# A change to a kernel

A Trainium2 kernel in Tile for eight cores. Each change is traced through the code before it is run; then its result is given, and at the end why.

## The inputs

From the reference program:

~~~python
D_MODEL = 1024
BATCH = 1
SEQ = 512
DEPTH = 2
CHUNK = 64
MEM_LEN = 256
Q_BLOCK = 128
RMS_EPS = 1e-6
NEG_INF = -1e30
FOX_HEAD_DIM = 64
FOX_HEADS = (D_MODEL // 2) // FOX_HEAD_DIM
DIFF_QK_DIM = 64
DIFF_V_DIM = 2 * DIFF_QK_DIM
DIFF_HEADS = (D_MODEL // 2) // DIFF_V_DIM
ATTN_IN_WIDTH = 3 * FOX_HEADS * FOX_HEAD_DIM + FOX_HEADS + DIFF_HEADS * (4 * DIFF_QK_DIM + DIFF_V_DIM)
MLSTM_HEADS = 4
MLSTM_V_DIM = D_MODEL // MLSTM_HEADS
MLSTM_QK_DIM = MLSTM_V_DIM // 2
MLSTM_CONV = 4
MLSTM_IN_WIDTH = 2 * MLSTM_HEADS * MLSTM_QK_DIM + 2 * MLSTM_HEADS * MLSTM_V_DIM + 2 * MLSTM_HEADS
XATTN_HEADS = 4
XATTN_HEAD_DIM = D_MODEL // XATTN_HEADS
D_FF = 256 * math.ceil(8 * D_MODEL / 3 / 256)
FFN_CONV = 3
N_EVEN = (DEPTH + 1) // 2
N_ODD = DEPTH // 2
kernel_name = "fox_diff_mlstm_convffn_hybrid"
~~~

The reference program's inputs, by name, type and shape, before any split over the cores:

~~~text
x: bfloat16 [1, 512, 1024]
mem: bfloat16 [1, 256, 1024]
mix_norm: bfloat16 [2, 1024]
xattn_norm: bfloat16 [2, 1024]
mem_norm: bfloat16 [2, 1024]
ffn_norm: bfloat16 [2, 1024]
attn_w_in: bfloat16 [1, 1024, 3080]
attn_fox_bf: bfloat16 [1, 8]
diff_lq1: bfloat16 [1, 64]
diff_lk1: bfloat16 [1, 64]
diff_lq2: bfloat16 [1, 64]
diff_lk2: bfloat16 [1, 64]
diff_subln: bfloat16 [1, 128]
attn_w_out: bfloat16 [1, 1024, 1024]
mlstm_w_in: bfloat16 [1, 1024, 3080]
mlstm_conv_qk: bfloat16 [1, 4, 1024]
mlstm_b_i: bfloat16 [1, 4]
mlstm_b_f: bfloat16 [1, 4]
mlstm_head_norm: bfloat16 [1, 1024]
mlstm_w_out: bfloat16 [1, 1024, 1024]
xattn_wq: bfloat16 [2, 1024, 1024]
xattn_wkv: bfloat16 [2, 1024, 2048]
xattn_wo: bfloat16 [2, 1024, 1024]
ffn_w_up: bfloat16 [2, 1024, 5632]
ffn_conv_w: bfloat16 [2, 3, 5632]
ffn_conv_b: bfloat16 [2, 5632]
ffn_w_down: bfloat16 [2, 2816, 1024]
final_norm: bfloat16 [1024]
~~~

## The kernel

This version passes the check below. Lines that stand in the diff are not repeated here, as marked.

~~~python
import math
import numpy as np
import concourse.bass as bass
from concourse import mybir
BF = mybir.dt.bfloat16
F32 = mybir.dt.float32
HF = mybir.dt.float16
A = mybir.AluOpType
ACT = mybir.ActivationFunctionType
AX = mybir.AxisListType
G8 = [list(range(8))]
EPS = 1e-6
S = 512
KT = 8
NEG = -1e30
LAM0 = 0.8 - 0.6 * math.exp(0.0)
def input_shard_spec():
    return {"ffn_w_down": (None, ("core_a", "core_b", "hbm"), None)}
def kernel(tc, ins, outs):
    nc = tc.nc
    V, SC, PE, GP, SP = nc.vector, nc.scalar, nc.tensor, nc.gpsimd, nc.sync
    from contextlib import ExitStack
    es = ExitStack()
    with es:
        wp = es.enter_context(tc.sbuf_pool(name="wp", bufs=1))
        wb = es.enter_context(tc.sbuf_pool(name="wb", bufs=3))
        cp = es.enter_context(tc.sbuf_pool(name="cp", bufs=1))
        ap_ = es.enter_context(tc.sbuf_pool(name="acts", bufs=1))
        tp = es.enter_context(tc.sbuf_pool(name="tmp", bufs=2))
# ... lines 30 to 35 stand in the diff
        GP.memset(ident_f[:], 0.0)
        GP.affine_select(out=ident_f[:], in_=ident_f[:], compare_op=A.not_equal, fill=1.0, base=0,
                         pattern=[[-1, 128]], channel_multiplier=1)
        ident = cp.tile([128, 128], BF, name="ident")
        V.tensor_copy(ident[:], ident_f[:])
        ident_h = cp.tile([128, 128], HF, name="ident_h")
        V.tensor_copy(ident_h[:], ident_f[:])
# ... lines 43 to 49 stand in the diff
        V.memset(ones[:], 1.0)
        epsc = cp.tile([128, 1], F32, name="epsc")
        V.memset(epsc[:], EPS)
        l16c = cp.tile([128, 1], F32, name="l16c")
        V.memset(l16c[:], math.log(1.0 / 16))
        l08c = cp.tile([128, 1], F32, name="l08c")
        V.memset(l08c[:], math.log(1.0 - LAM0))
        le2c = cp.tile([128, 1], F32, name="le2c")
        V.memset(le2c[:], math.log(EPS / 2))
        maskF = cp.tile([128, 128], BF, name="maskF")
        GP.memset(maskF[:], 0.0)
        GP.affine_select(out=maskF[:], in_=maskF[:], compare_op=A.is_ge, fill=NEG, base=0,
                         pattern=[[-1, 128]], channel_multiplier=1)
        maskT = cp.tile([128, 128], F32, name="maskT")
        GP.memset(maskT[:], 0.0)
        GP.affine_select(out=maskT[:], in_=maskT[:], compare_op=A.is_ge, fill=NEG, base=0,
                         pattern=[[1, 128]], channel_multiplier=-1)
# ... lines 67 to 99 stand in the diff
        SP.dma_start(out=pack[77:81, :], in_=ins["mlstm_conv_qk"][0, :, bass.ds(512 + hid * 128, 128)])
        SP.dma_start(out=pack[81:82, :], in_=ins["mlstm_head_norm"][:, bass.ds(pid * 128, 128)])
        lamv = cp.tile([128, 4, 64], BF, name="lamv")
        for i, n in enumerate(["diff_lq1", "diff_lk1", "diff_lq2", "diff_lk2"]):
            SP.dma_start(out=lamv[:, i, :], in_=ins[n][0].partition_broadcast(128))
# ... lines 105 to 142 stand in the diff
        load_ffn(0)
        def rstd_small(ss, n, eng=V):
            r = tp.tile([128, 1], F32, name="rs", tag="rs", bufs=8)
# ... lines 146 to 151 stand in the diff
            junk = tp.tile([128, 1024], BF, name="junk", tag="T2", bufs=8)
            SC.activation(junk[:], xb[:, b, :], ACT.Square, accum_out=rss[:, b:b + 1])
            pt = ps([128, 8, 128], BF)
            for k in range(8):
                PE.transpose(pt[:, k, :], xb[:, b, k * 128:(k + 1) * 128], ident[:])
            V.tensor_copy(xT[:, :, b * 128:(b + 1) * 128], pt[:])
        SC.activation(rss[:], rss[:], ACT.Ln, scale=1.0 / 1024, bias=epsc[:])
        SC.activation(rss[:], rss[:], ACT.Exp, scale=-0.5)
        pk_ps = ps([128, 128], BF)
        PE.transpose(pk_ps[:], pack[:], ident[:])
# ... lines 162 to 171 stand in the diff
            z = tp.tile([128, S], F32, name="z", tag="T2", bufs=8)
            V.tensor_scalar(z[:], z_ps[:], bias_ap, None, A.add)
            az = tp.tile([128, S], F32, name="az", tag="T2", bufs=8)
            SC.activation(az[:], z_ps[:], ACT.Abs, bias=bias_ap)
            SC.activation(az[:], az[:], ACT.Exp, scale=-1.0)
            SC.activation(az[:], az[:], ACT.Ln, bias=1.0)
            V.scalar_tensor_tensor(z[:], z[:], 0.0, az[:], A.min, A.subtract)
            Fb = ap_.tile([128, S], F32, name="Fb", tag="Fb")
            V.tensor_tensor_scan(Fb[:], ones[:], z[:], 0.0, A.mult, A.add)
            return Fb
        def proj(lhs_fn, m=128, src=None):
            p = ps([128, S])
# ... lines 184 to 192 stand in the diff
            rcb = tp.tile([128, 128], F32, name="rcb", tag="jk")
            V.tensor_copy(rcb[:], rss[:, b:b + 1].to_broadcast([128, 128]))
# ... lines 195 to 207 stand in the diff
        SC.activation(lz[:], lz[:], ACT.Exp, scale=-1.0)
        SC.activation(lz[:], lz[:], ACT.Ln, bias=1.0)
        V.scalar_tensor_tensor(lz[:], zc[:], 0.0, lz[:], A.min, A.subtract)
        Fps = ps([1, S])
        for b in range(4):
            PE.matmul(Fps[:, b * 128:], lz[:, b:b + 1], tri[:, 0:S - b * 128], start=(b == 0), stop=(b == 3),
                      skip_group_check=True)
        Frow = ap_.tile([1, S], F32, name="Frow")
        SC.copy(Frow[:], Fps[:])
        qkT = []
        for j in range(2):
            p = ps([128, S])
# ... lines 220 to 251 stand in the diff
                PT = tp.tile([128, S], F32, name="PT", tag="T2", bufs=8)
                if h == 0:
# ... lines 254 to 263 stand in the diff
                inc = cc.remote_dma_broadcast_einops(out[:], inp[:], remote_sem=recv, **kw)
                cc.wait_inc(recv, inc, acquire=[out[:]])
        memT = ap_.tile([128, 8, 256], BF, name="memT")
        mss = cp.tile([128, 2], F32, name="mss")
        for b in range(2):
            junk = tp.tile([128, 1024], BF, name="junk", tag="T2", bufs=8)
            SC.activation(junk[:], mem[:, b, :], ACT.Square, accum_out=mss[:, b:b + 1])
            pt = ps([128, 8, 128], BF)
            for k in range(8):
                PE.transpose(pt[:, k, :], mem[:, b, k * 128:(k + 1) * 128], ident[:])
            V.tensor_copy(memT[:, :, b * 128:(b + 1) * 128], pt[:])
        SC.activation(mss[:], mss[:], ACT.Ln, scale=1.0 / 1024, bias=epsc[:])
        SC.activation(mss[:], mss[:], ACT.Exp, scale=-0.5)
        mps = ps([128, 256])
        for b in range(2):
            rcb = tp.tile([128, 128], F32, name="rcb", tag="jk")
            V.tensor_copy(rcb[:], mss[:, b:b + 1].to_broadcast([128, 128]))
            PE.matmul(mps[:, b * 128:(b + 1) * 128], rcb[:], ident_f[:], start=True, stop=True)
        mrb = tp.tile([128, 256], F32, name="mrb", tag="T1", bufs=8)
        SC.copy(mrb[:], mps[:])
        wkl = ap_.tile([128, 8, 128], BF, name="wkl")
# ... lines 285 to 313 stand in the diff
        wif1 = wp.tile([128, 8, 2], BF, name="wif1")
        wslice("mlstm_w_in", 0, 2048 + hid, 1, wif1[:, :, 0:1])
        wslice("mlstm_w_in", 0, 2052 + hid, 1, wif1[:, :, 1:2])
        wslice("mlstm_w_in", 0, hid * 128, 128, mw[:, :, 0:128])
        wslice("mlstm_w_in", 0, 512 + hid * 128, 128, mw[:, :, 128:256])
        wslice("mlstm_w_in", 0, 1024 + pid * 128, 128, mw[:, :, 256:384])
        wslice("mlstm_w_in", 0, 2056 + pid * 128, 128, mw[:, :, 384:512])
        wout1 = big("wout1", ins["mlstm_w_out"][0])
        xwq[1] = big("xwq1", ins["xattn_wq"][1])
        xwo[1] = big("xwo1", ins["xattn_wo"][1])
        load_ffn(1)
        xres = ap_.tile([128, 8, 64], F32, name="xres0", tag="xres", bufs=2)
        pt = ps([128, 8, 64], BF)
        for k in range(8):
            PE.transpose(pt[:, k, :], x_own[:, k * 128:(k + 1) * 128], ident[0:64, 0:64])
        V.tensor_copy(xres[:], pt[:])
        def bc(ap, n=64):
            return ap.unsqueeze(2).to_broadcast([128, 8, n])
        def newres(old, y_ps):
            r = ap_.tile([128, 8, 64], F32, name="xres", tag="xres", bufs=2)
            V.tensor_tensor(r[:], old[:], y_ps[:].rearrange("p (a b) -> p a b", a=8), A.add)
            return r
        def sumsq_rstd(xr, extra=None):
            sq = tp.tile([128, 8, 64], BF, name="sq", tag="T1", bufs=8)
            SC.activation(sq[:], xr[:], ACT.Square)
            p = ps([128, 64])
            for k in range(8):
                PE.matmul(p[:], ones[:, 0:128], sq[:, k, :], start=(k == 0), stop=(k == 7))
            rs = tp.tile([128, 64], F32, name="rsb", tag="rsb")
            SC.activation(rs[:], p[:], ACT.Ln, scale=1.0 / 1024, bias=epsc[:])
            SC.activation(rs[:], rs[:], ACT.Exp, scale=-0.5, bias=l16c[:] if extra else 0.0)
            return rs
        def rsb(rs):
            return rs[:].unsqueeze(1).to_broadcast([128, 8, 64])
        def normed(xr, gain, dt=HF):
            t = tp.tile([128, 8, 64], F32, name="tg", tag="T2", bufs=8)
            V.tensor_tensor(t[:], xr[:], bc(gain), A.mult)
            rs = sumsq_rstd(xr)
            o = tp.tile([128, 8, 64], dt, name="xn", tag="T1", bufs=8)
# ... lines 353 to 382 stand in the diff
            lg = ps([128, 2, 256])
            for hh in range(2):
# ... lines 385 to 391 stand in the diff
            P = tp.tile([128, 2, 256], F32, name="xP", tag="T2", bufs=8)
            Pn = tp.tile([128, 2, 256], HF, name="xPn", tag="T1", bufs=8)
            sm = tp.tile([128, 2], F32, name="sm2", tag="sm2")
            tps = ps([128, 2, 2, 128], HF)
            for hh in range(2):
                SC.activation(P[:, hh, :], lg[:, hh, :], ACT.Exp, bias=nm[:, hh:hh + 1], accum_out=sm[:, hh:hh + 1])
            V.reciprocal(sm[:], sm[:])
            for hh in range(2):
                V.tensor_scalar(Pn[:, hh, :], P[:, hh, :], sm[:, hh:hh + 1], None, A.mult)
                for mt in range(2):
                    PE.transpose(tps[:, hh, mt, :], Pn[:, hh, mt * 128:(mt + 1) * 128], ident_h[:])
            PT = tp.tile([128, 2, 2, 128], HF, name="xPT", tag="T1", bufs=8)
            SC.copy(PT[:, 0], tps[:, 0])
            V.tensor_copy(PT[:, 1], tps[:, 1])
            op = ps([128, 512])
            for h in range(4):
                g, hh = h // 2, h % 2
# ... lines 409 to 415 stand in the diff
            V.tensor_copy(xo[:, 4:8], op[:, 256:512].rearrange("p (a b) -> p a b", a=4))
            yp = ps([128, 512])
            for ot in range(8):
                for k in range(8):
                    PE.matmul(yp[:, ot * 64:(ot + 1) * 64], xwo[l][:, k, ot * 128:(ot + 1) * 128], xo[:, k, :],
                              start=(k == 0), stop=(k == 7))
            return newres(x1, yp)
        def gather_norm(xr, gain):
            xn = normed(xr, gain)
            every = ap_.tile([128, 8, 512], HF, name="every", tag="every")
            exchange(every, xn, repeat="R p k t -> S p R (k t)")
            return every
# ... lines 428 to 440 stand in the diff
                us = []
                for h in range(2):
# ... lines 443 to 456 stand in the diff
                for m in range(3):
                    n = 128 if m < 2 else 96
                    PE.matmul(p[:], wdn[l][0:n, m, ft * 128:(ft + 1) * 128], hT[0:n, m, :], start=(m == 0), stop=(m == 2))
                eng = SC.copy if ft % 2 else V.tensor_copy
                eng(send[:, :, ft, :], p[:].rearrange("p (s t) -> p s t", s=8))
            recv = ap_.tile([128, 8, 512], HF, name="recv", tag="every")
            exchange(recv, send, rearrange="R p S f t -> S p R (f t)")
            yp = ps([128, 512])
            for r in range(8):
                PE.matmul(yp[:], ident[:], recv[:, r, :], start=(r == 0), stop=(r == 7))
            return newres(xr, yp)
        pr = tp.tile([128, 2, 64], F32, name="lampr", tag="lampr")
        V.tensor_tensor(pr[:], lamv[:, 0::2, :], lamv[:, 1::2, :], A.mult)
        ls = tp.tile([128, 2], F32, name="lams", tag="lams")
        V.tensor_reduce(ls[:], pr[:], AX.X, A.add)
        SC.activation(ls[:], ls[:], ACT.Exp)
        lam_init = LAM0
        nlam = cp.tile([128, 1], F32, name="nlam")
        V.tensor_scalar(nlam[:], ls[:, 1:2], ls[:, 0:1], lam_init, A.subtract, A.subtract)
        orc = ap_.tile([128, 8, 2, 64], F32, name="orc", tag="orc")
        exchange(orc, oT, rearrange="R p h (S t) -> S p R h t")
        dd = tp.tile([128, 4, 64], F32, name="dd", tag="T1", bufs=8)
        V.scalar_tensor_tensor(dd[:], orc[:, 1::2, 1, :], nlam[:], orc[:, 0::2, 1, :], A.mult, A.add)
        dsq = tp.tile([128, 4, 64], BF, name="dsq", tag="T1", bufs=8)
        SC.activation(dsq[:], dd[:], ACT.Square)
        dps = ps([128, 256])
        PE.matmul(dps[:], ones[:, 0:128], dsq[:].rearrange("p a b -> p (a b)"), start=True, stop=True)
# ... lines 484 to 501 stand in the diff
        for j in range(2):
            GP.tensor_copy(wif[:, j], wif1[:, :, j:j + 1].to_broadcast([128, 8, 128]))
        ifb_f = cp.tile([128, 2], F32, name="ifb_f")
        V.tensor_copy(ifb_f[:], ifb[:])
        ev1 = gather_norm(x3, g_mix(1))
        xs1 = esrc(ev1)
        f_ps = proj(lambda k: wif[:, 1, k, :], src=xs1)
        Fb = logsig_cumsum(f_ps, ifb_f[:, 1:2], "m")
        i_ps = proj(lambda k: wif[:, 0, k, :], src=xs1)
        ub = ap_.tile([128, S], F32, name="ub", tag="qkT0")
        V.scalar_tensor_tensor(ub[:], i_ps[:], ifb_f[:, 0:1], Fb[:], A.add, A.subtract)
        Mb = ap_.tile([128, S], F32, name="Mb", tag="qkT1")
        V.tensor_tensor_scan(Mb[:], ones[:], ub[:], 0.0, A.mult, A.max)
        ucol = ap_.tile([128, 4], F32, name="ucol")
        for j in range(4):
            jk = tp.tile([128, 128], F32, name="jk", tag="jk")
            V.scalar_tensor_tensor(jk[:], ub[:, j * 128:(j + 1) * 128], 1.0, ident_f[:], A.mult, A.mult,
                                   accum_out=ucol[:, j:j + 1])
        dfl = ap_.tile([128, S], F32, name="dfl", tag="vv")
        V.tensor_tensor(dfl[:], Fb[:], Mb[:], A.add)
        SC.activation(dfl[:], dfl[:], ACT.Exp, scale=-2.0, bias=le2c[:])
        GP.tensor_scalar(dfl[:], dfl[:], 1e18, None, A.min)
        qk = []
        for j in range(2):
            p = proj(lambda k: mw[:, k, j * 128:(j + 1) * 128], src=xs1)
            a = tp.tile([128, S], F32, name="ca", tag="T2", bufs=8)
            w = lambda t: pk[:, 73 + 4 * j + t:74 + 4 * j + t]
            SC.activation(a[:], p[:], ACT.Copy, scale=w(3))
            for t in (2, 1, 0):
                d = 3 - t
                V.scalar_tensor_tensor(a[:, d:], p[:, 0:S - d], w(t), a[:, d:], A.mult, A.add)
            th = tp.tile([128, S], F32, name="th", tag="T2", bufs=8)
            SC.activation(th[:], a[:], ACT.Tanh, scale=0.5)
# ... lines 535 to 540 stand in the diff
        SC.copy(vT[:], p[:])
        p = ps([128, 4, 128], HF)
# ... lines 543 to 554 stand in the diff
        for j in range(4):
            t0 = j * 128
            sp_ = ps([128, S])
            PE.matmul(sp_[:, t0:], qk[1][:, t0:t0 + 128], qk[0][:, t0:], start=True, stop=True)
            E = tp.tile([128, S], F32, name="E", tag="T2", bufs=8)
            md = tp.tile([128, 128], F32, name="md", tag="jk")
            V.tensor_tensor(md[:], maskT[:], Mb[:, t0:t0 + 128], A.subtract)
            SC.activation(E[:, t0:t0 + 128], md[:], ACT.Exp, bias=ucol[:, j:j + 1])
            if j < 3:
                SC.activation(E[:, t0 + 128:], Mb[:, t0 + 128:], ACT.Exp, bias=ucol[:, j:j + 1], scale=-1.0)
            Aj = tp.tile([128, S], BF, name="Aj", tag="T1", bufs=8)
            V.scalar_tensor_tensor(Aj[:, t0:], sp_[:, t0:], qks, E[:, t0:], A.mult, A.mult)
            PE.matmul(num[:, t0:], mv[:, j, :], Aj[:, t0:], start=(j == 0), stop=(j == 3))
            PE.matmul(den[:, t0:], ones[:, 0:128], Aj[:, t0:], start=(j == 0), stop=(j == 3))
        snd = ap_.tile([128, 2, S], BF, name="snd", tag="oT")
        V.tensor_tensor(snd[:, 0, :], num[:], gate[:], A.mult)
        nsq = tp.tile([128, S], BF, name="nsq", tag="T1", bufs=8)
        SC.activation(nsq[:], num[:], ACT.Square)
        d1 = tp.tile([128, S], F32, name="d1", tag="T2", bufs=8)
        SC.activation(d1[:], den[:], ACT.Square, scale=math.sqrt(EPS / 2))
        V.tensor_tensor(d1[:], d1[:], dfl[:], A.max)
        s2 = ps([128, S])
        PE.matmul(s2[:], ones[:, 0:128], nsq[:], start=True, stop=True)
        V.scalar_tensor_tensor(snd[:, 1, :], s2[:], 1.0 / 256, d1[:], A.mult, A.add)
        orc1 = ap_.tile([128, 8, 2, 64], BF, name="orc1", tag="orc")
        exchange(orc1, snd, rearrange="R p h (S t) -> S p R h t")
        hrs = tp.tile([128, 4, 64], F32, name="hrs", tag="T1", bufs=8)
        V.tensor_tensor(hrs[:], orc1[:, 0::2, 1, :], orc1[:, 1::2, 1, :], A.add)
        SC.activation(hrs[:], hrs[:], ACT.Ln)
        SC.activation(hrs[:], hrs[:], ACT.Exp, scale=-0.5)
        hn = tp.tile([128, 4, 2, 64], HF, name="hn", tag="T1", bufs=8)
        for j in range(2):
            V.tensor_tensor(hn[:, :, j, :], orc1[:, j::2, 0, :], hrs[:], A.mult)
        ksrc = [((lambda ot, r=r: wout1[:, r, ot * 128:(ot + 1) * 128]), hn[:, r // 2, r % 2, :]) for r in range(8)]
        x4 = token_local(1, x3, ksrc)
        x5 = ffn(1, x4)
        xf = normed(x5, g_fin)
        pt = ps([64, 8, 128], HF)
        for k in range(8):
            PE.transpose(pt[:, k, :], xf[:, k, :], ident_h[:])
        fo = ap_.tile([64, 1024], BF, name="fo")
        V.tensor_copy(fo[:, 0:512], pt[:, 0:4, :].rearrange("p a b -> p (a b)"))
        SC.copy(fo[:, 512:1024], pt[:, 4:8, :].rearrange("p a b -> p (a b)"))
        fe = wb.tile([64, 8, 1024], BF, name="fe", tag="wbig")
        exchange(fe, fo, repeat="R p f -> S p R f")
        SP.dma_start(out=outs[0][0].rearrange("(r p) f -> p r f", r=8), in_=fe[:])
~~~

## The check

Each version is built for the chip and then run in the instruction-level simulator with its race detector on. The run must end, and the outputs must be finite and agree with the reference within bounds. A version can fail by a data race, a semaphore race, a deadlock, NaN or inf, wrong values, a read of memory that it has not written, or a refusal by the build. The simulator fills memory that was never written with NaN and refuses most reads of bytes that still belong to an earlier tile. Tile gives a tile its slot at its first write; tiles of one tag take their slots in the order in which the code first writes them, while other ready work may be reordered; a deadlock over slots is found when the kernel is built.

## Change 1, to the kernel above

~~~diff
--- before.py
+++ after.py
@@ -30,6 +30,8 @@
         pp = es.enter_context(tc.psum_pool(name="ps", bufs=8))
         pid = nc.partition_id(engines=[mybir.EngineType.SP, mybir.EngineType.Activation, mybir.EngineType.Pool])
         hid = pid // 2
+        par = pid % 2
+        SC.preload_act_table_set("natural_log_exp_and_others")
         def ps(shape, dt=F32):
             return pp.tile(shape, dt, name="ps", tag="ps")
         ident_f = cp.tile([128, 128], F32, name="ident_f")
@@ -43,7 +45,7 @@
         onesr = cp.tile([1, 128], F32, name="onesr")
         V.memset(onesr[:], 1.0)
         tri = cp.tile([128, 512], F32, name="tri")
-        GP.memset(tri[:], -8.0)
+        GP.memset(tri[:], -1.0)
         GP.affine_select(out=tri[:], in_=tri[:], compare_op=A.is_ge, fill=0.0, base=0,
                          pattern=[[1, 512]], channel_multiplier=-1)
         ones = cp.tile([128, 512], BF, name="ones")
@@ -67,33 +69,38 @@
         maskD = cp.tile([128, 128], BF, name="maskD")
         V.memset(maskD[:], 0.0)
         V.memset(maskD[0:64, 64:128], NEG)
+        gpk = cp.tile([8, 128], BF, name="gpk")
+        SP.dma_start(out=gpk[:], in_=ins["mix_norm"][0].rearrange("(k p) -> k p", p=128))
         xb = ap_.tile([128, 4, 1024], BF, name="xb", tag="send")
         for b in range(4):
             SP.dma_start(out=xb[:, b, :], in_=ins["x"][0, b * 128:(b + 1) * 128, :])
         def wslice(name, l, col, n, tile_ap, eng=SP):
             eng.dma_start(out=tile_ap, in_=ins[name][l, :, bass.ds(col, n)].rearrange("(k p) c -> p k c", p=128))
         win = wp.tile([128, 8, 449], BF, name="win", tag="win")
-        wslice("attn_w_in", 0, 1536 + pid, 1, win[:, :, 448:449])
-        wslice("attn_w_in", 0, pid * 64, 64, win[:, :, 0:64])
-        wslice("attn_w_in", 0, 1544 + pid * 64, 64, win[:, :, 64:128])
-        wslice("attn_w_in", 0, 512 + pid * 64, 64, win[:, :, 128:192])
-        wslice("attn_w_in", 0, 2056 + pid * 64, 64, win[:, :, 192:256])
-        wslice("attn_w_in", 0, 1024 + pid * 64, 64, win[:, :, 256:320])
-        wslice("attn_w_in", 0, 2568 + hid * 128, 128, win[:, :, 320:448])
+        for col, n, at in ((1536 + pid, 1, 448), (1024 + pid * 64, 64, 256), (2568 + hid * 128, 128, 320),
+                           (pid * 64, 64, 0), (1544 + pid * 64, 64, 64), (512 + pid * 64, 64, 128),
+                           (2056 + pid * 64, 64, 192)):
+            wslice("attn_w_in", 0, col, n, win[:, :, at:at + n], eng=SC)
         wht = wb.tile([128, 2, 8, 449], HF, name="wht", tag="wbig")
         wkh = wb.tile([128, 2, 8, 256], HF, name="wkh", tag="wbig")
         whh, whlo = wht[:, 0], wht[:, 1].bitcast(BF)
         whl = [whh, whlo]
         foxb = cp.tile([128, 1], BF, name="foxb")
         SP.dma_start(out=foxb[:], in_=ins["attn_fox_bf"][0, bass.ds(pid, 1)].partition_broadcast(128))
-        x_own = ap_.tile([64, 1024], BF, name="x_own", tag="fo")
-        SP.dma_start(out=x_own[:], in_=ins["x"][0, bass.ds(pid * 64, 64), :])
         mem = ap_.tile([128, 2, 1024], BF, name="mem", tag="hT")
         SP.dma_start(out=mem[:], in_=ins["mem"][0].rearrange("(b p) d -> p b d", p=128))
         pack = cp.tile([128, 128], BF, name="pack")
         V.memset(pack[:], 0.0)
-        for i, n in enumerate(["mix_norm", "xattn_norm", "mem_norm", "ffn_norm"]):
+        for i, n in enumerate(["mix_norm", "mem_norm", "xattn_norm", "ffn_norm"]):
             SP.dma_start(out=pack[16 * i:16 * i + 16, :], in_=ins[n].rearrange("l (k p) -> (l k) p", p=128))
+        wkv = []
+        for l in range(2):
+            t = wp.tile([128, 8, 256], BF, name=f"wkv{l}")
+            wslice("xattn_wkv", l, pid * 128, 128, t[:, :, 0:128])
+            wslice("xattn_wkv", l, 1024 + pid * 128, 128, t[:, :, 128:256])
+            wkv.append(t)
+        x_own = ap_.tile([64, 1024], BF, name="x_own", tag="fo")
+        SP.dma_start(out=x_own[:], in_=ins["x"][0, bass.ds(pid * 64, 64), :])
         SP.dma_start(out=pack[64:72, :], in_=ins["final_norm"].rearrange("(k p) -> k p", p=128))
         SP.dma_start(out=pack[72:73, :], in_=ins["diff_subln"][:, :])
         SP.dma_start(out=pack[73:77, :], in_=ins["mlstm_conv_qk"][0, :, bass.ds(hid * 128, 128)])
@@ -105,38 +112,23 @@
         ifb = cp.tile([128, 2], BF, name="ifb")
         SP.dma_start(out=ifb[:, 0:1], in_=ins["mlstm_b_i"][0, bass.ds(hid, 1)].partition_broadcast(128))
         SP.dma_start(out=ifb[:, 1:2], in_=ins["mlstm_b_f"][0, bass.ds(hid, 1)].partition_broadcast(128))
-        wkv = []
+        cpk = cp.tile([16, 384], BF, name="cpk")
+        V.memset(cpk[:], 0.0)
         for l in range(2):
-            t = wp.tile([128, 8, 256], BF, name=f"wkv{l}")
-            wslice("xattn_wkv", l, pid * 128, 128, t[:, :, 0:128])
-            wslice("xattn_wkv", l, 1024 + pid * 128, 128, t[:, :, 128:256])
-            wkv.append(t)
+            for h in range(2):
+                c = h * 2816 + pid * 352
+                SP.dma_start(out=cpk[8 * l + 3 * h:8 * l + 3 * h + 3, 0:352], in_=ins["ffn_conv_w"][l, :, bass.ds(c, 352)])
+                SP.dma_start(out=cpk[8 * l + 6 + h:8 * l + 7 + h, 0:352], in_=ins["ffn_conv_b"][l:l + 1, bass.ds(c, 352)])
         def big(name, src):
             t = wb.tile([128, 8, 1024], BF, name=name, tag="wbig")
             SP.dma_start(out=t[:], in_=src.rearrange("(k p) c -> p k c", p=128))
             return t
-        wo_fox = wb.tile([128, 8, 1024], BF, name="wo_fox", tag="wbig")
-        SP.dma_start(out=wo_fox[0:64], in_=ins["attn_w_out"][0, 0:512, :].rearrange("(k p) c -> p k c", p=64))
-        wo_diff = wp.tile([128, 4, 1024], BF, name="wo_diff")
-        SP.dma_start(out=wo_diff[:], in_=ins["attn_w_out"][0, 512:1024, :].rearrange("(k p) c -> p k c", p=128))
-        xwq, xwo, wup, wdn, cw, cb = [None, None], [None, None], [None, None], [None, None], [None, None], [None, None]
+        wo0 = big("wo0", ins["attn_w_out"][0])
+        xwq, xwo, wup, wdn = [None, None], [None, None], [None, None], [None, None]
         def load_ffn(l):
             wup[l] = wp.tile([128, 8, 704], BF, name=f"wup{l}", tag="wup")
             wslice("ffn_w_up", l, pid * 352, 352, wup[l][:, :, 0:352])
             wslice("ffn_w_up", l, 2816 + pid * 352, 352, wup[l][:, :, 352:704])
-            cw[l] = cp.tile([128, 2, 3, 3], BF, name=f"cw{l}")
-            cb[l] = cp.tile([128, 2, 3], BF, name=f"cb{l}")
-            V.memset(cw[l][:], 0.0)
-            V.memset(cb[l][:], 0.0)
-            for h in range(2):
-                for m in range(3):
-                    n = 128 if m < 2 else 96
-                    SP.dma_start(out=cw[l][0:n, h, m, :],
-                                 in_=ins["ffn_conv_w"][l, :, bass.ds(h * 2816 + pid * 352 + m * 128, n)].rearrange("t p -> p t"),
-                                 allow_slow_non_contiguous=True)
-                    SP.dma_start(out=cb[l][0:n, h, m:m + 1],
-                                 in_=ins["ffn_conv_b"][l, bass.ds(h * 2816 + pid * 352 + m * 128, n)].unsqueeze(1),
-                                 allow_slow_non_contiguous=True)
             wdn[l] = wp.tile([128, 3, 1024], BF, name=f"wdn{l}", tag="wdnn")
             SP.dma_start(out=wdn[l][:, 0:2, :], in_=ins["ffn_w_down"][l, 0:256, :].rearrange("(k p) c -> p k c", p=128))
             SP.dma_start(out=wdn[l][0:96, 2, :], in_=ins["ffn_w_down"][l, 256:352, :])
@@ -146,6 +138,13 @@
             SC.activation(r[:], ss, ACT.Ln, scale=1.0 / n, bias=epsc[:])
             SC.activation(r[:], r[:], ACT.Exp, scale=-0.5)
             return r
+        g0_ps = ps([128, 8], BF)
+        PE.transpose(g0_ps[:], gpk[:], ident[0:8, 0:8])
+        g0 = cp.tile([128, 8], F32, name="g0")
+        V.tensor_copy(g0[:], g0_ps[:])
+        for k in range(8):
+            SC.activation(whh[:, k, :], win[:, k, :], ACT.Copy, scale=g0[:, k:k + 1])
+            V.scalar_tensor_tensor(whlo[:, k, :], win[:, k, :], g0[:, k:k + 1], whh[:, k, :], A.mult, A.subtract)
         xT = ap_.tile([128, 8, 512], BF, name="xT", tag="every")
         rss = cp.tile([128, 4], F32, name="rss")
         for b in range(4):
@@ -162,10 +161,15 @@
         pk = cp.tile([128, 128], F32, name="pk")
         V.tensor_copy(pk[:], pk_ps[:])
         g_mix = lambda l: pk[:, 8 * l:8 * l + 8]
-        g_xat = lambda l: pk[:, 16 + 8 * l:24 + 8 * l]
-        g_mem = lambda l: pk[:, 32 + 8 * l:40 + 8 * l]
+        g_mem = lambda l: pk[:, 16 + 8 * l:24 + 8 * l]
+        g_xat = lambda l: pk[:, 32 + 8 * l:40 + 8 * l]
         g_ffn = lambda l: pk[:, 48 + 8 * l:56 + 8 * l]
         g_fin = pk[:, 64:72]
+        cw_ps = ps([128, 3, 16], BF)
+        for m in range(3):
+            PE.transpose(cw_ps[:, m, :], cpk[:, m * 128:(m + 1) * 128], ident[0:16, 0:16])
+        cwf = cp.tile([128, 3, 16], F32, name="cwf")
+        V.tensor_copy(cwf[:], cw_ps[:])
         foxb_f = cp.tile([128, 1], F32, name="foxb_f")
         V.tensor_copy(foxb_f[:], foxb[:])
         def logsig_cumsum(z_ps, bias_ap, tagp):
@@ -184,9 +188,6 @@
             for k in range(8):
                 PE.matmul(p[0:m, :], lhs_fn(k), src(k), start=(k == 0), stop=(k == 7))
             return p
-        for k in range(8):
-            V.tensor_scalar(whh[:, k, :], win[:, k, :], g_mix(0)[:, k:k + 1], None, A.mult)
-            V.scalar_tensor_tensor(whlo[:, k, :], win[:, k, :], g_mix(0)[:, k:k + 1], whh[:, k, :], A.mult, A.subtract)
         hl = [(e, k) for e in range(2) for k in range(8)]
         rps = ps([128, S])
         for b in range(4):
@@ -195,13 +196,15 @@
             PE.matmul(rps[:, b * 128:(b + 1) * 128], rcb[:], ident_f[:], start=True, stop=True)
         rb = tp.tile([128, S], F32, name="rb", tag="T2", bufs=8)
         SC.copy(rb[:], rps[:])
-        vv = ap_.tile([128, 4, 192], F32, name="vv")
+        vv = ap_.tile([128, 4, 256], F32, name="vv")
+        GP.memset(vv[:, :, 0:128], 0.0)
         zc = cp.tile([128, 4], F32, name="zc")
         for b in range(4):
             p = ps([128, 193])
             for i, (e, k) in enumerate(hl):
                 PE.matmul(p[:], xT[:, k, b * 128:(b + 1) * 128], whl[e][:, k, 256:449], start=(i == 0), stop=(i == 15))
-            SC.activation(vv[:, b, :], p[:, 0:192], ACT.Copy, scale=rss[:, b:b + 1])
+            SC.activation(vv[:, b, bass.ds(par * 64, 64)], p[:, 0:64], ACT.Copy, scale=rss[:, b:b + 1])
+            SC.activation(vv[:, b, 128:256], p[:, 64:192], ACT.Copy, scale=rss[:, b:b + 1])
             V.tensor_scalar(zc[:, b:b + 1], p[:, 192:193], rss[:, b:b + 1], foxb_f[:], A.mult, A.add)
         lz = cp.tile([128, 4], F32, name="lz")
         SC.activation(lz[:], zc[:], ACT.Abs)
@@ -220,32 +223,37 @@
             for i, (e, k) in enumerate(hl):
                 PE.matmul(p[:], whl[e][:, k, j * 128:(j + 1) * 128], xT[:, k, :], start=(i == 0), stop=(i == 15))
             t = ap_.tile([128, S], F32, name=f"qkT{j}")
-            V.tensor_tensor(t[:], p[:], rb[:], A.mult)
+            V.scalar_tensor_tensor(t[:], p[:], 1.0 if j else 0.125, rb[:], A.mult, A.mult)
             qkT.append(t)
         qT, kT = qkT
-        oT = ap_.tile([128, 2, S], F32, name="oT", tag="oT")
-        GP.memset(oT[64:128, 0, :], 0.0)
-        for h in range(2):
-            po = 64 * h
-            msk = maskD if h else maskF
-            dv0, dvn = (64, 128) if h else (0, 64)
-            op = ps([128, S])
-            for i in range(4):
-                n = (i + 1) * 128
+        def attention():
+            oT = ap_.tile([128, 2, S], F32, name="oT", tag="oT")
+            steps = [(i, h) for i in (3, 2, 1, 0) for h in (0, 1)]
+            ops = [ps([128, S]), ps([128, S])]
+            sps, Ps, PTs = {}, {}, {}
+            def logits(i, h):
+                po, n = 64 * h, (i + 1) * 128
                 sp_ = ps([128, S])
                 PE.matmul(sp_[:, 0:n], qT[po:po + 64, i * 128:n], kT[po:po + 64, 0:n], start=True, stop=False)
                 if h == 0:
                     PE.matmul(sp_[:, 0:n], onesr[:], Frow[:, 0:n], start=False, stop=False)
-                PE.matmul(sp_[:, i * 128:n], ident[:], msk[:], start=False, stop=True)
+                PE.matmul(sp_[:, i * 128:n], ident[:], (maskD if h else maskF)[:], start=False, stop=True)
+                sps[i, h] = sp_
+            def softmax(i, h):
+                n = (i + 1) * 128
+                sp_ = sps.pop((i, h))
                 nm = tp.tile([128, 1], F32, name="nm", tag="nm", bufs=4)
                 P = tp.tile([128, S], F32, name="P", tag="T2", bufs=8)
                 sm = tp.tile([128, 1], F32, name="sm", tag="sm", bufs=4)
                 V.tensor_reduce(nm[:], sp_[:, 0:n], AX.X, A.max, negate=True)
-                V.tensor_scalar(nm[:], nm[:], 0.125, None, A.mult)
-                SC.activation(P[:, 0:n], sp_[:, 0:n], ACT.Exp, bias=nm[:], scale=0.125, accum_out=sm[:])
+                SC.activation(P[:, 0:n], sp_[:, 0:n], ACT.Exp, bias=nm[:], accum_out=sm[:])
                 V.reciprocal(sm[:], sm[:])
                 dg = tp.tile([128, 128], F32, name="dg", tag="dg")
                 V.tensor_scalar(dg[:], ident_f[:], sm[:], None, A.mult)
+                Ps[i, h] = (P, dg)
+            def transp(i, h):
+                n = (i + 1) * 128
+                P, dg = Ps.pop((i, h))
                 tps = ps([128, S])
                 for j in range(i + 1):
                     PE.matmul(tps[:, j * 128:(j + 1) * 128], P[:, j * 128:(j + 1) * 128], dg[:], start=True, stop=True)
@@ -254,10 +262,26 @@
                     SC.copy(PT[:, 0:n], tps[:, 0:n])
                 else:
                     V.tensor_copy(PT[:, 0:n], tps[:, 0:n])
+                PTs[i, h] = PT
+            def pv(i, h):
+                PT = PTs.pop((i, h))
                 for j in range(i + 1):
-                    PE.matmul(op[0:dvn, i * 128:n], vv[:, j, dv0:dv0 + dvn], PT[:, j * 128:(j + 1) * 128],
-                              start=(j == 0), stop=(j == i))
-            SC.copy(oT[0:dvn, h, :], op[0:dvn, :])
+                    PE.matmul(ops[h][:, i * 128:(i + 1) * 128], vv[:, j, h * 128:(h + 1) * 128],
+                              PT[:, j * 128:(j + 1) * 128], start=(j == 0), stop=(j == i))
+            with tc.manual_schedule(engines={mybir.EngineType.PE}):
+                for st in steps[:3]:
+                    logits(*st)
+                for n, st in enumerate(steps):
+                    softmax(*st)
+                    transp(*st)
+                    if n:
+                        pv(*steps[n - 1])
+                    if n + 3 < 8:
+                        logits(*steps[n + 3])
+                pv(*steps[-1])
+            SC.copy(oT[:, 0, :], ops[0][:])
+            V.tensor_copy(oT[:, 1, :], ops[1][:])
+            return oT
         def exchange(out, inp, **kw):
             with tc.collective(replica_groups=G8, shared_outs=[out[:]], sems=1) as cc:
                 (recv,) = cc.sems
@@ -285,29 +309,36 @@
         for l in range(2):
             for k in range(8):
                 g = g_mem(l)[:, k:k + 1]
-                V.tensor_scalar(wkh[:, l, k, :], wkv[l][:, k, :], g, None, A.mult)
+                GP.tensor_scalar(wkh[:, l, k, :], wkv[l][:, k, :], g, None, A.mult)
                 if l == 0:
                     V.scalar_tensor_tensor(wkl[:, k, :], wkv[l][:, k, 0:128], g, wkh[:, l, k, 0:128], A.mult, A.subtract)
         kvs = []
         for l in range(2):
-            send_k = tp.tile([128, 256], F32 if l == 0 else HF, name="ksend", tag="ksend", bufs=2)
-            send_v = tp.tile([128, 256], HF, name="vsend", tag="vsend", bufs=2)
+            if l == 0:
+                send = tp.tile([128, 384], F32, name="kvsend", tag="kvsend", bufs=2)
+                send_k, send_v = send[:, 0:256], send[:, 256:384].bitcast(HF)
+            else:
+                send = tp.tile([128, 512], HF, name="kvsend1", tag="kvsend", bufs=2)
+                send_k, send_v = send[:, 0:256], send[:, 256:512]
             p = ps([128, 256])
             lhs = [wkh[:, l, k, 0:128] for k in range(8)] + ([wkl[:, k, :] for k in range(8)] if l == 0 else [])
             for i, w in enumerate(lhs):
                 PE.matmul(p[:], w, memT[:, i % 8, :], start=(i == 0), stop=(i == len(lhs) - 1))
-            V.tensor_tensor(send_k[:], p[:], mrb[:], A.mult)
+            V.tensor_tensor(send_k, p[:], mrb[:], A.mult)
             p = ps([128, 2, 128])
             for mt in range(2):
                 for k in range(8):
                     PE.matmul(p[:, mt, :], memT[:, k, mt * 128:(mt + 1) * 128], wkh[:, l, k, 128:256],
                               start=(k == 0), stop=(k == 7))
                 SC.activation(send_v[:, mt * 128:(mt + 1) * 128], p[:, mt, :], ACT.Copy, scale=mss[:, mt:mt + 1])
-            kK = ap_.tile([128, 8, 256], F32 if l == 0 else HF, name=f"kK{l}")
-            kV = ap_.tile([128, 8, 256], HF, name=f"kV{l}")
-            exchange(kK, send_k, repeat="R p f -> S p R f")
-            exchange(kV, send_v, repeat="R p f -> S p R f")
-            kvs.append((kK, kV))
+            kv = ap_.tile([128, 8, 384 if l == 0 else 512], F32 if l == 0 else HF, name=f"kv{l}")
+            exchange(kv, send, repeat="R p f -> S p R f")
+            if l == 0:
+                kvs.append((lambda r, kv=kv: kv[:, r, 0:256],
+                            lambda r, a, b, kv=kv: kv[:, r, 256:384].bitcast(HF)[:, a:b]))
+            else:
+                kvs.append((lambda r, kv=kv: kv[:, r, 0:256], lambda r, a, b, kv=kv: kv[:, r, 256 + a:256 + b]))
+        oT = attention()
         xwq[0] = big("xwq0", ins["xattn_wq"][0])
         xwo[0] = big("xwo0", ins["xattn_wo"][0])
         mw = wp.tile([128, 8, 512], BF, name="mw", tag="win")
@@ -353,30 +384,37 @@
             V.tensor_tensor(o[:], t[:], rsb(rs), A.mult)
             return o
         def token_local(l, xr, ksrc):
-            yp = ps([128, 512])
-            for ot in range(8):
-                for i, (lf, rhs) in enumerate(ksrc):
-                    PE.matmul(yp[:, ot * 64:(ot + 1) * 64], lf(ot), rhs, start=(i == 0), stop=(i == len(ksrc) - 1))
-            x1 = newres(xr, yp)
-            ts = []
+            yps = [ps([128, 4, 64]), ps([128, 4, 64])]
+            for i, (lf, rhs) in enumerate(ksrc):
+                for ot in range(8):
+                    PE.matmul(yps[ot // 4][:, ot % 4, :], lf(ot), rhs, start=(i == 0 and ot % 4 == 0),
+                              stop=(i == len(ksrc) - 1), skip_group_check=True)
+            x1 = ap_.tile([128, 8, 64], F32, name="xres", tag="xres", bufs=2)
             t = tp.tile([128, 8, 64], HF, name="tq", tag="T1", bufs=8)
+            ts = [t]
             if l == 0:
                 tf = tp.tile([128, 8, 64], F32, name="tqf", tag="T2", bufs=8)
-                V.tensor_tensor(tf[:], x1[:], bc(g_xat(l)), A.mult)
-                SC.copy(t[:], tf[:])
                 tl = tp.tile([128, 8, 64], BF, name="tql", tag="T1", bufs=8)
-                V.tensor_tensor(tl[:], tf[:], t[:], A.subtract)
-                ts = [t, tl]
-            else:
-                V.tensor_tensor(t[:], x1[:], bc(g_xat(l)), A.mult)
-                ts = [t]
+                ts.append(tl)
+            for c in range(2):
+                sl = slice(4 * c, 4 * c + 4)
+                V.tensor_tensor(x1[:, sl], xr[:, sl], yps[c][:], A.add)
+                V.tensor_tensor((tf if l == 0 else t)[:, sl], x1[:, sl], g_xat(l)[:, sl].unsqueeze(2).to_broadcast([128, 4, 64]), A.mult)
+                if l == 0:
+                    SC.copy(t[:, sl], tf[:, sl])
+            if l == 0:
+                for c in range(2):
+                    sl = slice(4 * c, 4 * c + 4)
+                    V.tensor_tensor(tl[:, sl], tf[:, sl], t[:, sl], A.subtract)
             rs = sumsq_rstd(x1, 1.0 / 16)
             qp = ps([128, 512])
-            for ot in range(8):
-                for k in range(8):
-                    for t in ts:
-                        PE.matmul(qp[:, ot * 64:(ot + 1) * 64], xwq[l][:, k, ot * 128:(ot + 1) * 128], t[:, k, :],
-                                  start=(k == 0 and t is ts[0]), stop=(k == 7 and t is ts[-1]))
+            for c in range(2):
+                for t in ts:
+                    for k in range(4 * c, 4 * c + 4):
+                        for ot in range(8):
+                            PE.matmul(qp[:, ot * 64:(ot + 1) * 64], xwq[l][:, k, ot * 128:(ot + 1) * 128], t[:, k, :],
+                                      start=(k == 0 and ot == 0 and t is ts[0]), stop=(k == 7 and t is ts[-1]),
+                                      skip_group_check=True)
             xq = tp.tile([128, 8, 64], F32 if l == 0 else HF, name="xq", tag="T2", bufs=8)
             V.tensor_tensor(xq[:], qp[:].rearrange("p (a b) -> p a b", a=8), rsb(rs), A.mult)
             kK, kV = kvs[l]
@@ -385,7 +423,7 @@
                 for g in range(2):
                     h = g * 2 + hh
                     for dt in range(2):
-                        PE.matmul(lg[g * 64:(g + 1) * 64, hh, :], xq[:, h * 2 + dt, :], kK[:, h * 2 + dt, :],
+                        PE.matmul(lg[g * 64:(g + 1) * 64, hh, :], xq[:, h * 2 + dt, :], kK(h * 2 + dt),
                                   start=(dt == 0), stop=(dt == 1))
             nm = tp.tile([128, 2], F32, name="nm2", tag="nm2")
             V.tensor_reduce(nm[:], lg[:], AX.X, A.max, negate=True)
@@ -409,7 +447,7 @@
                 for dt in range(2):
                     r = h * 2 + dt
                     for mt in range(2):
-                        PE.matmul(op[:, r * 64:(r + 1) * 64], kV[:, r, mt * 128:(mt + 1) * 128],
+                        PE.matmul(op[:, r * 64:(r + 1) * 64], kV(r, mt * 128, (mt + 1) * 128),
                                   PT[:, hh, mt, g * 64:(g + 1) * 64], start=(mt == 0), stop=(mt == 1))
             xo = tp.tile([128, 8, 64], HF, name="xo", tag="T1", bufs=8)
             SC.copy(xo[:, 0:4], op[:, 0:256].rearrange("p (a b) -> p a b", a=4))
@@ -428,13 +466,12 @@
         def esrc(every):
             v = every[:].rearrange("p r (k t) -> p r k t", k=8)
             return lambda k: v[:, :, k, :]
+        def ln_table(after):
+            with tc.issue_after(after.ins):
+                SC.preload_act_table_set("natural_log_exp_and_others")
         def ffn(l, xr):
             every = gather_norm(xr, g_ffn(l))
             src = esrc(every)
-            cwf = tp.tile([128, 2, 3, 3], F32, name="cwf", tag="cwf")
-            V.tensor_copy(cwf[:], cw[l][:])
-            cbf = tp.tile([128, 2, 3], F32, name="cbf", tag="cbf")
-            V.tensor_copy(cbf[:], cb[l][:])
             hT = ap_.tile([128, 3, S], HF, name="hT", tag="hT")
             for m in range(3):
                 n = 128 if m < 2 else 96
@@ -443,14 +480,15 @@
                     c0 = h * 352 + m * 128
                     p = proj(lambda k: wup[l][:, k, c0:c0 + n], m=n, src=src)
                     a = tp.tile([128, S], F32, name="ca", tag="T2", bufs=8)
-                    w = lambda t: cwf[0:n, h, m, t:t + 1]
-                    SC.activation(a[0:n, :], p[0:n, :], ACT.Identity, bias=cbf[0:n, h, m:m + 1], scale=w(2))
+                    w = lambda t: cwf[0:n, m, 8 * l + 3 * h + t:8 * l + 3 * h + t + 1]
+                    SC.activation(a[0:n, :], p[0:n, :], ACT.Identity, bias=cwf[0:n, m, 8 * l + 6 + h:8 * l + 7 + h], scale=w(2))
                     V.scalar_tensor_tensor(a[0:n, 1:], p[0:n, 0:S - 1], w(1), a[0:n, 1:], A.mult, A.add)
                     V.scalar_tensor_tensor(a[0:n, 2:], p[0:n, 0:S - 2], w(0), a[0:n, 2:], A.mult, A.add)
                     us.append(a)
                 gl = tp.tile([128, S], F32, name="gl", tag="T2", bufs=8)
-                SC.activation(gl[0:n, :], us[0][0:n, :], ACT.Gelu_apprx_tanh)
+                last = SC.activation(gl[0:n, :], us[0][0:n, :], ACT.Gelu_apprx_tanh)
                 V.tensor_tensor(hT[0:n, m, :], gl[0:n, :], us[1][0:n, :], A.mult)
+            ln_table(last)
             send = ap_.tile([128, 8, 8, 64], HF, name="send", tag="send")
             for ft in range(8):
                 p = ps([128, S])
@@ -484,18 +522,20 @@
         drs = tp.tile([128, 4, 64], F32, name="drs", tag="T1", bufs=8)
         SC.activation(drs[:], dps[:].rearrange("p (a b) -> p a b", a=4), ACT.Ln, scale=1.0 / 128, bias=epsc[:])
         SC.activation(drs[:], drs[:], ACT.Exp, scale=-0.5, bias=l08c[:])
-        fh = tp.tile([64, 8, 64], HF, name="fh", tag="T1", bufs=8)
-        SC.copy(fh[:], orc[0:64, :, 0, :])
-        fl = tp.tile([64, 8, 64], BF, name="fl", tag="T1", bufs=8)
-        V.tensor_tensor(fl[:], orc[0:64, :, 0, :], fh[:], A.subtract)
+        ff = tp.tile([128, 4, 64], F32, name="ff", tag="T1", bufs=8)
+        fh = tp.tile([128, 4, 64], HF, name="fh", tag="T1", bufs=8)
+        fl = tp.tile([128, 4, 64], BF, name="fl", tag="T1", bufs=8)
+        GP.tensor_tensor(ff[:], orc[:, 0::2, 0, :], orc[:, 1::2, 0, :], A.add)
+        GP.tensor_copy(fh[:], ff[:])
+        GP.tensor_tensor(fl[:], ff[:], fh[:], A.subtract)
         dnf = tp.tile([128, 4, 64], F32, name="dnf", tag="T1", bufs=8)
         V.scalar_tensor_tensor(dnf[:], dd[:], pk[:, 72:73], drs[:], A.mult, A.mult)
         dn = tp.tile([128, 4, 64], HF, name="dn", tag="T1", bufs=8)
         V.tensor_copy(dn[:], dnf[:])
         dl = tp.tile([128, 4, 64], BF, name="dl", tag="T1", bufs=8)
         V.tensor_tensor(dl[:], dnf[:], dn[:], A.subtract)
-        ksrc = [((lambda ot, r=r: wo_fox[0:64, r, ot * 128:(ot + 1) * 128]), f[:, r, :]) for r in range(8) for f in (fh, fl)]
-        ksrc += [((lambda ot, r=r: wo_diff[:, r, ot * 128:(ot + 1) * 128]), d[:, r, :]) for r in range(4) for d in (dn, dl)]
+        ksrc = [((lambda ot, r=r: wo0[:, r, ot * 128:(ot + 1) * 128]), f[:, r % 4, :])
+                for r in range(8) for f in ((fh, fl) if r < 4 else (dn, dl))]
         x2 = token_local(0, xres, ksrc)
         x3 = ffn(0, x2)
         wif = wp.tile([128, 2, 8, 128], BF, name="wif", tag="wif")
@@ -535,6 +575,13 @@
             o = ap_.tile([128, S], HF, name=f"mqk{j}")
             V.scalar_tensor_tensor(o[:], th[:], 1.0, a[:], A.add, A.mult)
             qk.append(o)
+        og_ps = proj(lambda k: mw[:, k, 384:512], src=xs1)
+        gate = ap_.tile([128, S], F32, name="gate")
+        last = SC.activation(gate[:], og_ps[:], ACT.Tanh, scale=0.5)
+        hg = cp.tile([128, 1], F32, name="hg")
+        V.tensor_scalar(hg[:], pk[:, 81:82], 0.5, None, A.mult)
+        V.tensor_scalar(gate[:], gate[:], 1.0, hg[:], A.add, A.mult)
+        ln_table(last)
         mv = ap_.tile([128, 4, 128], HF, name="mv", tag="wkl")
         p = proj(lambda k: mw[:, k, 256:384], src=xs1)
         vT = tp.tile([128, S], HF, name="vT", tag="T1", bufs=8)
@@ -543,12 +590,6 @@
         for b in range(4):
             PE.transpose(p[:, b, :], vT[:, b * 128:(b + 1) * 128], ident_h[:])
         SC.copy(mv[:], p[:])
-        og_ps = proj(lambda k: mw[:, k, 384:512], src=xs1)
-        gate = ap_.tile([128, S], F32, name="gate")
-        SC.activation(gate[:], og_ps[:], ACT.Tanh, scale=0.5)
-        hg = cp.tile([128, 1], F32, name="hg")
-        V.tensor_scalar(hg[:], pk[:, 81:82], 0.5, None, A.mult)
-        V.tensor_scalar(gate[:], gate[:], 1.0, hg[:], A.add, A.mult)
         num = ps([128, S])
         den = ps([128, S])
         qks = 0.25 * (128 ** -0.5)
~~~

### Trace

1. The hunks in order.
 - Start: `par = pid % 2`; an activation table preload on SC.
 - `tri` filled with -1.0, was -8.0.
 - Loads: new `gpk` [8,128]; `win` slices go to the SC queue; `pack` rows 16..47 swap order; `wkv` and `x_own` move.
 - `cpk` [16,384] replaces `cw`/`cb`; `wo0` (tag wbig) replaces `wo_fox` and `wo_diff`.
 - `g0` by PE transpose; `whh`/`whlo` built earlier, on SC and V.
 - `g_mem`/`g_xat` offsets; `cwf` [128,3,16] by three transposes.
 - `vv` widens to 256 columns, with a zeroed part and a write at `par * 64`.
 - q scaled by 0.125; `attention()` pipelines over eight ps slots under `manual_schedule`, and is called after the kv part.
 - `kvsend` and `kv0`/`kv1` merge K and V in one exchange each.
 - `token_local`: two half PSUM tiles, loops swapped, `start` once per bank.
 - `ln_table` after Gelu and after the gate Tanh; `ff`/`fh`/`fl` on GP; gate moved up.

2. Is the scale still consistent? Before, `exp(0.125*(qk - 8F) + nm)` with `nm` multiplied by 0.125. Now `1.0 if j else 0.125` scales j=0. `whl` columns 0:128 are fox q and diff q (`at` 0 and 64), so j=0 is q for both. `tri` at -1 makes `Frow` equal to -F, added once by `onesr`. The logit is qk/8 - F on both sides; `nm` is the plain negated max. The mask of -1e30 is still crushing. Closed.

3. `win` slices: (1536+pid,1,448), (1024+64pid,64,256), (2568+128hid,128,320), (64pid,64,0), (1544+64pid,64,64), (512+64pid,64,128), (2056+64pid,64,192). The seven ranges cover 0..448 and equal the removed lines. `pid` is held for Activation, so the SC queue can address with it. Closed.

4. `g0`: `gpk` row k holds gains k*128..k*128+127; the transpose gives [128,8], column k the gain of contraction tile k, equal to `g_mix(0)`. A 2-byte transpose writes paired slots (the Trainium skill's PSUM page); counts of 8 and 16 are even, and starts at 32-byte steps for `cw_ps` are word-aligned. `ident` is written before. Closed.

5. `cpk`: memset covers 16x384, DMAs fill columns 0:352. For l=0: h=0 weights rows 0..2, h=1 rows 3..5, biases rows 6 and 7; for l=1: 8..10, 11..13, 14, 15. The reader takes `8 * l + 3 * h + t` and `8 * l + 6 + h`: the same rows. m=2 uses n=96, columns 256..351, all loaded. `pack`: mix 0, mem 16, xattn 32, ffn 48; `g_mem` at 16 and `g_xat` at 32 agree. Closed.

6. `vv`: GP zeroes 0:128, then SC writes 64 columns at 0 or 64, and 128:256. Could the PE read an unwritten byte? Columns 0:128 are zeroed for all b, 128:256 written for b=0..3, so none. The SC write comes after the GP write in code on overlapping bytes, and Tile adds that wait. h=0 reads `vv[:, j, 0:128]`: output rows par*64..+63 are the fox head, the others are exact zeros, so `oT[:, 0, :]` is fully written. h=1 reads 128:256, the diff values.

7. After the exchange, `ff[:, i] = orc[:, 2i, 0] + orc[:, 2i+1, 0]`: core 2i fills rows 0:64, core 2i+1 rows 64:128. That is head 2i above head 2i+1, rows 128i..128i+127 of the output weight. `wo0` by `(k p)` with p=128 has those as k=i; diff rows start at 512, k=4. `ksrc` pairs r<4 with `f[:, r]` and r=4..7 with `dn[:, r-4]`. Matches. The three GP operands are SBUF. GP to GP reads stay in the same partitions, and Tile orders them. Closed.

8. PSUM slots in `attention`. First writes: sp0, sp1, sp2, tps0, sp3, tps1, ops[0], sp4, tps2, ops[1], sp5, and so on. At n=1, when sp4 is asked for: sp2 and sp3 live, tps1 perhaps live, ops[0]; five with sp4. At n=2: sp3, sp4, tps2, two ops, sp5: six. At n=7: tps7 and two ops. Each older sp is freed by V and SC reads that need no later PE work; each tps by its PT copy. Eight slots suffice in the fixed PE order. Does PT hold T2 up? P_n frees after `transp`, PT_n after `pv` one step on: about four of eight. `dg` has two and one is needed per step. `nm` and `sm` have four. No cycle.

9. Group flags in `ops[h]`: i=3 takes columns 384:512, j=0 starts, j=3 stops; then i=2 takes 256:384. A `start` clears the bits of the whole bank, but not data (the Trainium skill, PSUM page). Every earlier i group is complete by then, so lost bits matter to none. Last, i=0: j=0 both starts and stops. Closed.

10. kv: l=0 `send` [128,384] F32; columns 256:384 bitcast to HF give 256 halves, filled by mt=0 (0:128) and mt=1 (128:256). `send_k` takes 0:256. Whole tile written before the exchange. Reader `kv[:, r, 256:384].bitcast(HF)[:, a:b]` has a=0 or 128. l=1: V at `256 + a`. Bytes: 12 KiB + 8 KiB = the former 8+4+4+4. `kvsend` 2 x 1536 equals 2 x 1024 + 2 x 512. Could the fp16 pairs carried as F32 look like NaN? An F32 exponent of all ones needs the upper half at 0x7F80 or more, itself an fp16 NaN; finite values give none. Lambdas bind `kv` by default argument. Closed.

11. `token_local`: for i=0, ot=0 `start` clears the bank and writes columns 0:64; ot=1..3 without start find clear bits and overwrite; ot=4 starts the second bank. i=1 accumulates everywhere. Could ot=1 run before ot=0 and be cleared? All i=0 matmuls need the same `fh` slice and weight tile, so they become ready together; two TensorE writes into one bank of a tile keep queue order, and MATMULs complete in program order. Could i=8 (`dn`) overtake i=0 while GP is slow? It writes the same columns as i=0 of the same ot, so it stays behind it. No early clear.

12. `qp`: one start, at c=0, ts[0], k=0, ot=0. Then ts[0] k=0..3, `tl` k=0..3, ts[0] k=4..7, `tl` k=4..7; each of eight columns gets 8 x len(ts) terms. Last trip k=7, ts[-1] stops. All of them write the one bank of `qp`, and two TensorE writes into one bank of a tile keep queue order, so c=1 cannot run first. `x1`, `t`, `tf`, `tl` are each written for both halves before whole-tile reads. xres slots: `xr` is freed after the second add, so the closing `newres` finds one.

13. T1 slots: dd, dsq, drs, ff, fh, fl, dnf, dn, dl are nine against eight. dl needs one freed: dsq goes after the dps matmul, dd and drs after dnf; none waits on dl. Then tq, tl, sq with four of fh, fl, dn, dl held: seven. No cycle. wbig: first writes are wo0, then wht, wkh, xwq0, xwo0; wht frees after the projections and wkh after kv, and neither needs xwq0. wo0 frees in `token_local(0)`, as `wo_fox` did, letting a later load in. Space falls by the 8 KiB of `wo_diff`, more than `vv` (1 KiB) and the small tiles add.

14. `ln_table`: only a table load ordered after `last`. The Trainium skill says a pass puts a load before an activation that needs one, so a later Tanh or Gelu is not left with a wrong set. The gate block moved earlier still reads `xs1`, `mw` and `pk`, all written. The internals of `issue_after` and `manual_schedule` are not printed.

15. Weighing: no fault survived. The riskiest new access is the single-start accumulation over shared banks in `token_local`, closed by `start=(i == 0 and ot % 4 == 0)` being the first write to each bank; next is the parity write into `vv`, closed by `GP.memset(vv[:, :, 0:128], 0.0)`. The forecast is that the version passes; the remaining doubt is builder behaviour around the manual PE order.

Verdict before the run: it passes the check (chance of passing: 86 in 100).

### Result

The version passed the check.

## Why change 1 passed

A near version produced NaN or inf:

~~~text
concourse.bass_interp.WorkerFailure: Worker process crashed during simulation: 1 (exit code 1), 3 (exit code 1)
Worker 1 raised bass_rust.NonfiniteError: kvsend_515 has 1043 nan elements, 1.0609944661458335%
(The other workers' errors are in this exception's `raised`, and on stderr.)
~~~

From that version to this one:

~~~diff
--- before.py
+++ after.py
@@ -315,8 +315,10 @@
         kvs = []
         for l in range(2):
-            nk = 512 if l == 0 else 256
-            send = tp.tile([128, nk + 256], HF, name="kvsend", tag="kvsend", bufs=2)
-            send_k = send[:, 0:nk].bitcast(F32) if l == 0 else send[:, 0:nk]
-            send_v = send[:, nk:nk + 256]
+            if l == 0:
+                send = tp.tile([128, 384], F32, name="kvsend", tag="kvsend", bufs=2)
+                send_k, send_v = send[:, 0:256], send[:, 256:384].bitcast(HF)
+            else:
+                send = tp.tile([128, 512], HF, name="kvsend1", tag="kvsend", bufs=2)
+                send_k, send_v = send[:, 0:256], send[:, 256:512]
             p = ps([128, 256])
             lhs = [wkh[:, l, k, 0:128] for k in range(8)] + ([wkl[:, k, :] for k in range(8)] if l == 0 else [])
@@ -330,8 +332,11 @@
                               start=(k == 0), stop=(k == 7))
                 SC.activation(send_v[:, mt * 128:(mt + 1) * 128], p[:, mt, :], ACT.Copy, scale=mss[:, mt:mt + 1])
-            kv = ap_.tile([128, 8, nk + 256], HF, name=f"kv{l}")
+            kv = ap_.tile([128, 8, 384 if l == 0 else 512], F32 if l == 0 else HF, name=f"kv{l}")
             exchange(kv, send, repeat="R p f -> S p R f")
-            kvs.append((lambda r, kv=kv, l=l, nk=nk: kv[:, r, 0:nk].bitcast(F32) if l == 0 else kv[:, r, 0:nk],
-                        lambda r, a, b, kv=kv, nk=nk: kv[:, r, nk + a:nk + b]))
+            if l == 0:
+                kvs.append((lambda r, kv=kv: kv[:, r, 0:256],
+                            lambda r, a, b, kv=kv: kv[:, r, 256:384].bitcast(HF)[:, a:b]))
+            else:
+                kvs.append((lambda r, kv=kv: kv[:, r, 0:256], lambda r, a, b, kv=kv: kv[:, r, 256 + a:256 + b]))
         oT = attention()
         xwq[0] = big("xwq0", ins["xattn_wq"][0])
~~~

The version holds most narrowly where K and V of layer 0 share one exchange. `send = tp.tile([128, 384], F32, ...)` carries 256 float32 K values and 256 fp16 V values packed two to a word.

Rule: the simulator checks most operands that an instruction or a DMA reads, `exchange`'s source among them, in the dtype of the view through which they are read, whatever bitcast view wrote them. `exchange` reads `send` through `inp[:]`, with no bitcast, so here that is the dtype with which the tile is declared.

The near version declared this tile as `HF` with 512 + 256 = 768 columns and wrote K through `.bitcast(F32)`. Each K word then reads as two fp16 elements. Its low half is mantissa bits, whose five fp16 exponent bits are all ones about once in 32. The message fits: 1043 at 1.06099% gives 98304 = 128 × 768 elements. The low halves number 128 × 256 = 32768, and 32768 / 32 = 1024.

In the F32 tile, K reads as itself. A packed V pair reads as nonfinite only if its upper half has magnitude bits of 0x7F80 or more, already an fp16 NaN. `kv0` has the same dtype and row layout. Layer 1 holds only fp16, so `HF` suits it.

The near version's bytes were likely sound on a chip, since send and receive tiles had one dtype; not run.

The trace in hindsight. The forecast was right. Step 10 decided it: it asked whether fp16 pairs carried as F32 could look like NaN and closed it with 0x7F80. It did not mention the opposite packing, float32 in an `HF` tile, which is what the near version shows failing. Step 15 ranked the `token_local` accumulation and the `vv` write above this place.



Steps 8 and 14 rested on unseen behaviour of `manual_schedule` and `issue_after`. The pass settles both for this build and simulator run, along with the single-start bank accumulation of steps 11 and 12.

To carry over. When a change packs two dtypes into one tile for a merged exchange, check each region's bits as elements of the dtype of every view through which they are read, which for an exchange without a bitcast is the declared dtype: float32 low halves can read as fp16 NaN, whereas finite fp16 pairs cannot read as nonfinite float32.
